# A change to a kernel

A Trainium2 kernel in Tile. Each change is traced through the code before it is run; then its result is given, and at the end why.

## The inputs

From the reference program:

~~~python
D_MODEL = 1024
BATCH = 1
SEQ = 512
DEPTH = 2
RET_HEADS = 4
RET_DK = 128
RET_DV = 128
RET_CHUNK = 128
ROPE_BASE = 10000.0
GDN_HEADS = 4
GDN_DK = 128
GDN_DV = 128
GDN_CHUNK = 64
SHORT_CONV = 4
RET_WIDTH = RET_HEADS * RET_DV
GDN_WIDTH = GDN_HEADS * GDN_DV
MIX0_OUT = RET_WIDTH + GDN_WIDTH
MIX0_SPLITS = (RET_HEADS * RET_DK, RET_HEADS * RET_DK, RET_WIDTH, RET_WIDTH,
               GDN_HEADS * GDN_DK, GDN_HEADS * GDN_DK, GDN_WIDTH, GDN_WIDTH,
               GDN_HEADS, GDN_HEADS)
MIX0_IN = sum(MIX0_SPLITS)
D_RNN = D_MODEL
LRU_BLOCKS = 8
LRU_BLOCK = D_RNN // LRU_BLOCKS
LRU_CONV = 4
LRU_C = 8.0
D_FF = ((8 * D_MODEL // 3 + 127) // 128) * 128
FFN_CONV = 3
EPS = 1e-6
N_EVEN = (DEPTH + 1) // 2
N_ODD = DEPTH // 2
HEAD_DIM = 64
BLK = 128
GRID_W = 64
WIN_HEADS = 4
WIN_KV_HEADS = 2
WINDOW = 128
MLA_HEADS = 4
MLA_Q_RANK = 256
MLA_KV_RANK = 128
MLA_NOPE = 64
MLA_ROPE = 32
MLA_V = 64
AX_HEADS = 4
AX_KV_HEADS = 2
DIFF_HEADS = 4
DIFF_QK = 32
DIFF_V = 64
def setup_inputs(seed=0):
    out = dict(first_inputs(seed))
    for name, value in second_inputs(seed + 1).items():
        if name != "x":
            out[name + "_2"] = value
    return out
def setup_inputs(seed=0):
    import zlib
    import numpy as np
    out = dict(_drawn_inputs(seed))
    spreads = {}
    factors = {'norm_ffn': 2.779,
     'gdn_out_gain': 5.445,
     'lru_b_a': 8.0,
     'lru_b_x': 8.0,
     'ffn_conv_b': 5.039,
     'norm_final': 2.689,
     'win_sink_2': 8.0,
     'mla_q_norm_2': 8.0,
     'mla_kv_norm_2': 8.0,
     'ax_q_norm_2': 8.0,
     'ax_k_norm_2': 8.0,
     'diff_lambda_2': 2.762,
     'diff_subln_2': 8.0}
    for name, (base, spread) in spreads.items():
        noise = np.random.default_rng([zlib.crc32(name.encode()), seed]).standard_normal(out[name].shape)
        drawn = base * np.exp(spread * noise) if base else spread * noise
        out[name] = __import__('jax').numpy.asarray(drawn.astype(out[name].dtype))
    for name, factor in factors.items():
        out[name] = (out[name] * factor).astype(out[name].dtype)
    return out
~~~

## The kernel

This version passes the check below. Parts that the changes do not touch are left out, as marked.

~~~python
import math
from contextlib import ExitStack, contextmanager, nullcontext
from itertools import cycle
import numpy as np
import concourse.bass as bass
import concourse.tile as tile
from concourse import mybir
F32 = mybir.dt.float32
F32R = mybir.dt.float32r
AF = mybir.ActivationFunctionType
ALU = mybir.AluOpType
AX = mybir.AxisListType
PSUM = bass.MemoryType.PSUM
P = 128
T = 512
D = 1024
KC = D // P
HALVES = (slice(0, T // 2), slice(T // 2, T))
NB = T // P
# ... lines 20 to 23 left out
EPS2 = 1e-5
ALPHA = 4.0 ** 0.25
NEG = -1e30
SLOPES = [2.0 ** -(k + 1.0) for k in range(8)]
class Packer:
    def __init__(self):
        self.parts, self.at, self.n = [], {}, 0
    def add(self, name, a):
        a = np.asarray(a, np.float32).reshape(P, -1)
        self.at[name] = (self.n, a.shape[1])
# ... lines 34 to 36 left out
        return np.ascontiguousarray(np.concatenate(self.parts, axis=1))
# ... lines 38 to 113 left out
def units_ft(w):
    k, n = w.shape
    return np.ascontiguousarray(w.reshape(k // P, P, n // P, P).transpose(2, 1, 0, 3)).reshape(n // P, P, k)
# ... lines 117 to 155 left out
def layout(i):
# ... lines 157 to 161 left out
    o["w0_ba"] = units_ft(np.concatenate([w[:, 4096:4104], np.zeros((D, 120), f)], axis=1))
    s = [w[:, k * 512 : (k + 1) * 512] for k in range(8)]
    o["w0_gdn"] = units_ft(np.concatenate([s[4], s[5], s[6]], axis=1))
    o["w0_ret"] = units_ft(np.concatenate([s[0], s[1], s[3], s[7]], axis=1))
    o["w0_v"] = units_ft(s[2])
    o["w0_out"] = units_ft(i["ret_gdn_w_out"][0])
    o["wl_in"] = units_ft(i["lru_w_in"][0])
    o["wl_a"] = np.ascontiguousarray(i["lru_w_a"][0].transpose(1, 0, 2)).reshape(1, P, D)
    o["wl_x"] = np.ascontiguousarray(i["lru_w_x"][0].transpose(1, 0, 2)).reshape(1, P, D)
    o["wl_out"] = units_ft(i["lru_w_out"][0])
    down = units_ft
    for l in range(2):
        o[f"wu{l}"] = units_ft(i["ffn_w_up"][l])
        o[f"wd{l}"] = down(i["ffn_w_down"][l])
        for s_ in range(2):
            o[f"wg{l}{s_}"] = units_ft(i["ffn_w_gu_2"][l, s_])
# ... lines 178 to 184 left out
        rsw = np.concatenate([rope[:, 16:], rope[:, :16]], axis=1)
        o[f"wi{l}"] = units_ft(
            np.concatenate(
# ... lines 188 to 191 left out
                axis=1,
            )
        )
        o[f"wv{l}"] = units_ft(np.concatenate([a[:, 384:], c[:, 384:], d[:, 512:]], axis=1))
        o[f"wx{l}"] = units_ft(np.concatenate([cq[h] for h in HP] + [c[:, 256:384]], axis=1))
        uq = i["mla_w_uq_2"][l]
        parts = []
        for h in range(4):
            m = uq[:, 96 * h : 96 * h + 96]
            parts += [m, m[:, 80:96], m[:, 64:80]]
        o[f"wuq{l}"] = units_tf(np.concatenate(parts, axis=1), 2)
        ukv = i["mla_w_ukv_2"][l]
        o[f"wuk{l}"] = np.ascontiguousarray(
            np.concatenate(
                [ukv[:, 128 * h : 128 * h + 64] for h in range(4)] + [ukv[:, 128 * h + 64 : 128 * h + 128] for h in range(4)],
                axis=1,
            )
        ).reshape(1, P, 512)
        wo = i["w_out_2"][l]
# ... lines 211 to 217 stand in the diff
    x = np.zeros((2, 64, 32, 16), np.float32)
    for c in range(2):
        for j in range(16):
            x[c, :, 16 * c + j, j] = 1.0
    o["cx"] = x.reshape(P, 512)
    o["cr"] = ret_consts().array()
    o["cd"] = ret_decays()
    o["ca"] = att_consts().array()
    return o
class Meta(dict):
    pass
# ... lines 229 to 238 left out
class Prog:
    def __init__(self, tc, I, ctx):
        self.tc, self.nc, self.I = tc, tc.nc, I
# ... lines 242 to 244 left out
        self.main = ctx.enter_context(tc.tile_pool(name="main", bufs=1))
        self.psa = ctx.enter_context(tc.tile_pool(name="psa", bufs=1, space=PSUM))
        vi = vec_index()
        self.vi = vi.at
        self.vecs = self.main.tile([P, vi.n], F32, tag="vecs", name="vecs")
        cb = base_consts()
        cbt = self.main.tile([P, cb.n], F32, tag="cb", name="cbt")
        self.ident = self.sl(cbt, cb, "ident")
        self.blk64 = self.sl(cbt, cb, "blk64")
        self.half2 = self.sl(cbt, cb, "half2")
        nc.sync.dma_start(self.vecs[:, :KC], I["vecs"][:, :KC])
        self.h = [self.main.tile([P, T], F32, tag="h", name=self.nm("h"), bufs=KC) for _ in range(KC)]
        nc.sync.dma_start(self.h[0], I["xT"][0:P, :])
        self.first = [self.weights(I["w0_ba"][0], KC)]
        for k in range(1, KC):
            nc.sync.dma_start(self.h[k], I["xT"][k * P : (k + 1) * P, :])
        self.first.append(self.weights(I["w0_gdn"][KC // 2], KC))
        nc.sync.dma_start(cbt, I["cb"])
        nc.sync.dma_start(self.vecs[:, KC:], I["vecs"][:, KC:])
        self.ones = self.main.tile([P, 1], F32, tag="ones", name="ones")
        nc.vector.memset(self.ones, 1.0)
        self.mean = self.main.tile([P, P], F32R, tag="mean", name="mean")
        self.mhalf = self.main.tile([P, 1], F32, tag="mhalf", name="mhalf")
# ... lines 268 to 271 left out
    def v(self, name, c=None):
        a, n = self.vi[name]
        if c is None:
            return self.vecs[:, a : a + n]
        return self.vecs[:, a + c : a + c + 1]
    def nm(self, s):
        self.uid += 1
        return f"{s}_{self.uid}"
    @contextmanager
    def phase(self, name, psum, **bufs):
        with ExitStack() as ctx:
            self.pool = ctx.enter_context(self.tc.tile_pool(name=name, bufs=1, reuse_waits="tile"))
            self.bufs = bufs
            if psum is not None:
                self.psum, self.around = psum, None
                self.psp = ctx.enter_context(self.tc.tile_pool(name=name + "_ps", bufs=1, space=PSUM, reuse_waits="tile"))
            yield self.pool
    def share(self, ctx):
        self.psum = {"acc": 2, "s": 2, "t": 2, "o": 1}
        self.psp = ctx.enter_context(self.tc.tile_pool(name="ps", bufs=1, space=PSUM, reuse_waits="tile"))
    def t(self, s="t", dt=F32, tag="e"):
        return self.pool.tile([P, T], dt, tag=tag, name=self.nm(s), bufs=self.bufs[tag])
    def n(self, s="n"):
        return self.norms.tile([P, T], F32, tag="n", name=self.nm(s))
    def bct(self):
        return self.main.tile([P, T], F32, tag="bc", name=self.nm("bc"), bufs=2)
    def sm(self, n, s="sm", shape=None):
        return self.main.tile(list(shape or (P, n)), F32, tag="sm", name=self.nm(s), bufs=24)
    def acc(self):
        return self.pt(tag=next(self.around) if self.around else "acc")
    def stp(self):
        return self.psa.tile([P, T], F32, tag="st", name=self.nm("st"), bufs=1)
    def pt(self, shape=(P, T), tag="s"):
        return self.psp.tile(list(shape), F32, tag=tag, name=self.nm("ps" + tag), bufs=self.psum[tag])
# ... lines 306 to 309 left out
    def load_split(self, src, n, pool=None):
        nc = self.nc
        raw = self.main.tile([P, 1024], F32, tag="wr", name=self.nm("wr"), bufs=3)
        if pool is None:
            hi = self.main.tile([P, 1024], F32R, tag="wh", name=self.nm("wh"), bufs=2)
            lo = self.main.tile([P, 1024], F32R, tag="wl", name=self.nm("wl"), bufs=2)
        else:
            hi = pool.tile([P, n], F32R, tag=self.nm("wh"), name=self.nm("wh"))
# ... lines 318 to 324 left out
    def split(self, src, hi, lo):
        nc = self.nc
        nc.scalar.activation(hi, src, AF.Copy)
        nc.vector.tensor_tensor(lo, src, hi.bitcast(F32), op=ALU.subtract)
    def xpair(self, tag="x"):
        if tag == "x":
            return (
                self.main.tile([P, T], F32R, tag="x", name=self.nm("xh"), bufs=16),
                self.main.tile([P, T], F32R, tag="x", name=self.nm("xl"), bufs=16),
            )
        return self.t("ph", F32R, tag), self.t("pl", F32R, tag)
    def mm3(self, ps, wh, wl, xh, xl, start, stop):
        nc = self.nc
        nc.tensor.matmul(ps, wh, xh, start=start, stop=False)
        nc.tensor.matmul(ps, wh, xl, start=False, stop=False)
        nc.tensor.matmul(ps, wl, xh, start=False, stop=stop)
    def weights(self, src, nk, tag=None):
# ... lines 342 to 348 left out
        for k0 in range(0, nk, 8):
            n = min(8, nk - k0)
            raw = self.main.tile([P, 1024], F32, tag="wr", name=self.nm("wr"), bufs=3)
            nc.sync.dma_start(raw[:, : n * P], src[:, k0 * P : (k0 + n) * P])
            for j0 in range(0, n, 4):
                m = min(4, n - j0)
                hi, lo = self.xpair(tag)
                self.split(raw[:, j0 * P : (j0 + m) * P], hi[:, : m * P], lo[:, : m * P])
                out += [(hi[:, k * P : (k + 1) * P], lo[:, k * P : (k + 1) * P]) for k in range(m)]
        return out
    def mac(self, W, X, cols=slice(0, T), tag=None, off=None):
        ps = self.pt(tag=tag) if tag else self.acc()
# ... lines 361 to 363 left out
        for k, (wh, wl) in enumerate(W):
            self.mm3(o, wh, wl, X[k][0][:, cols], X[k][1][:, cols], k == 0 and off is None, k == len(W) - 1)
        return ps
    def proj(self, src, X, nk=KC):
        return self.mac(self.weights(src, nk), X)
    def chunks(self, srcs, X, evac, group, lag=0):
        W = [self.weights(srcs[i], KC, None if i < 2 else "m") for i in range(group)]
        for cols in HALVES:
            for i in range(group):
                evac(i, self.mac(W[i], X, cols), cols)
                next(self.tail, None)
        for i, ps in self.lagged(srcs[group:], X, lag):
            evac(group + i, ps, slice(0, T))
    def rsq(self, out, src, scale, eps):
        nc = self.nc
        nc.vector.tensor_scalar(out, src, scale, eps, op0=ALU.mult, op1=ALU.add)
        self.invroot(out)
    def invroot(self, t):
        self.nc.gpsimd.tensor_tensor(t, t, self.mhalf[:, 0:1].to_broadcast(list(t.shape)), op=ALU.pow)
    def tok_sums(self, sqs):
        ps = self.stp()
        for tb in range(NB):
            for j, sq in enumerate(sqs):
                self.nc.tensor.matmul(
                    ps[:, tb : tb + 1], sq[:, tb * P : (tb + 1) * P], self.ones[:, 0:1], start=j == 0, stop=j == len(sqs) - 1
                )
        return ps
    def spread(self, rs, ps=None):
        ps = ps or self.stp()
        for j in range(rs.shape[1]):
            self.nc.tensor.transpose(ps[:, j * P : (j + 1) * P], rs[:, j : j + 1].to_broadcast([P, P]), self.ident)
        return ps
    def bcast(self, rs):
        ps = self.spread(rs)
        bc = self.bct()
        self.nc.scalar.copy(bc[:], ps[:])
        return bc
    def rms_in(self, h, gain, first=False):
        nc = self.nc
        X, tot = [], self.bct()
        sqs = [tot] + [self.main.tile([P, T], F32, tag="x", name=self.nm("sq"), bufs=16) for _ in range(KC - 2)] + [self.bct()]
# ... lines 405 to 411 stand in the diff
            if 0 < k < KC - 1:
                nc.gpsimd.tensor_tensor(tot[:], tot[:], sq[:], op=ALU.add)
            g = self.v(gain, k)
            nc.scalar.activation(hi[:], h[k][:], AF.Copy, scale=g)
            nc.vector.scalar_tensor_tensor(
                out=lo[:], in0=h[k][:], scalar=g, in1=hi[:].bitcast(F32), op0=ALU.mult, op1=ALU.subtract
            )
            if k == KC - 1:
                nc.scalar.activation(sq[:], h[k][:], AF.Square)
            X.append((hi, lo))
        def scale():
            ps = self.tok_sums((tot, sq))
            rs = self.sm(NB, "rs")
            self.rsq(rs[:], ps[:, :NB], 1.0 / D, EPS1)
            return self.bcast(rs[:])
        return X, scale
    def lagged(self, srcs, X, lag):
        made = []
        for i, src in enumerate(srcs):
            made.append((i, self.proj(src, X)))
            if len(made) > lag:
                yield made.pop(0)
        yield from made
    def conv_ffn(self, h, l):
        nc, I = self.nc, self.I
        X, scale = self.rms_in(h, f"norm_ffn{l}")
        bc = None
        for half in range(2):
            mid, c = [], []
            chs = [part * FC + j for j in range(half * HF, half * HF + HF) for part in range(2)]
            for i, ps in self.lagged([I[f"wu{l}"][ch] for ch in chs], X, 2 if half == 0 else 0):
                ch = chs[i]
                bc = bc if bc is not None else scale()
                u = self.t("u")
                nc.vector.tensor_tensor(u[:], ps[:], bc[:], op=ALU.mult)
                e = self.t("cv")
                nc.scalar.activation(e[:], u[:], AF.Identity, bias=self.v(f"fcb{l}", ch), scale=self.v(f"fcw{l}2", ch))
# ... lines 449 to 459 left out
                hi, lo = self.xpair("m")
# ... lines 461 to 465 left out
    def conv4(self, u, pre, ch, bias=None):
# ... lines 467 to 481 left out
    def lru_body(self, h, pool):
        nc, I = self.nc, self.I
# ... lines 484 to 495 left out
        X, scale = self.rms_in(h, "norm_mix1")
# ... lines 497 to 499 left out
        after = last = None
# ... lines 501 to 516 left out
        def decay(n):
            nonlocal after
            with self.tc.issue_after(last):
                for m in range(n - 4, n):
                    a, r, i = st[m]
                    nc.scalar.activation(a[:], r[:], AF.Exp, scale=cl[:, m : m + 1])
                    after = nc.scalar.activation(r[:], r[:], AF.Tanh, scale=cl[:, m : m + 1]).ins
# ... lines 524 to 527 left out
        bc = None
        for n in range(KC + 1):
            if n < KC:
                _, ps = next(xp)
                bc = bc if bc is not None else scale()
# ... lines 533 to 556 left out
        ys = []
# ... lines 558 to 567 left out
        for nb in range(KC):
            ps = self.proj(self.I[w][nb], ys)
            self.nc.vector.tensor_tensor(h[nb][:], ps[:], h[nb][:], op=ALU.add)
    def split_x(self, h):
        X = []
# ... lines 573 to 583 left out
    def out_norm(self, x, src, Y, c, l, s, late=2, out=None):
# ... lines 585 to 597 left out
        s1, s2 = None, None
        def square(k):
            nonlocal s2
            sq = self.n("sq")
# ... lines 602 to 606 left out
        for nb in range(E):
            put(nb, self.mac(self.weights(src(nb), nk), Y, off=off), slice(0, T))
            square(nb)
            s1 = self.total(s1, x[nb], nc.gpsimd if self.around else nc.vector)
        W = [self.weights(src(nb), nk, "m") for nb in range(E, KC)]
        X = [] if out is not None else [self.xpair() for _ in range(KC)]
        def products(cols, tags):
            n = cols.stop - cols.start
            sh = s1[:, cols]
            for i, nb in enumerate(range(E, KC)):
                put(nb, self.mac(W[i], Y, cols, tags and tags[i % 2], off), cols)
                xs = x[nb][:, cols]
                sq = self.n("sq")
# ... lines 620 to 626 left out
        def stats(cols, sums):
            tb = (cols.stop - cols.start) // P
# ... lines 629 to 647 left out
            bc = self.n("bc")
# ... lines 649 to 675 left out
        sums = products(HALVES[1], None if self.around else "st")
# ... lines 677 to 682 left out
    def swiglu(self, x, X, l, s, out=None, scale=None):
        bc = None
        nc, I = self.nc, self.I
        wg = I[f"wg{l}{s}"]
        for half in range(2):
            mid, sg = [], {}
            def evac(i, ps, cols):
                nonlocal bc
                j, n = i // 2, cols.stop - cols.start
                if scale is not None:
                    bc = bc if bc is not None else scale()
# ... lines 694 to 709 left out
            first = half == 0
# ... lines 711 to 723 left out
    def mixer0(self, h):
        bufs = dict(e=5, z=4, v=4, q=5, k=4, k2=4, qd=4, r=7, o=4, dm=1, w=4)
# ... lines 726 to 732 left out
        for tb in range(NB):
            q = slice(tb * P, (tb + 1) * P)
            self.nc.scalar.activation(out[:, q], x[:, q], AF.Copy, scale=c[:, tb : tb + 1])
    def trans4(self, src, dst, sl=None):
        for tb in range(NB):
            q = slice(tb * P, (tb + 1) * P)
            self.nc.tensor.transpose(dst[:, q], src[:, q], self.ident)
    def copy_act(self, src, s="cp", tag="e"):
# ... lines 741 to 743 left out
    def mixer0_body(self, h, pool):
        nc, I, tc = self.nc, self.I, self.tc
        X, scale = self.rms_in(h, "norm_mix0", first=True)
# ... lines 747 to 751 left out
        def project(hd, which, ps, ss, zt):
# ... lines 753 to 767 left out
            sq = self.t("sq")
            nc.scalar.activation(sq[:], pz[:], AF.Square)
            nc.vector.tensor_reduce(ss[:, which, :], self.v3(sq), axis=AX.X, op=ALU.add)
        ps, psk = (self.mac(w, X) for w in self.first)
        bc = scale()
# ... lines 773 to 775 left out
        for tb in range(NB):
# ... lines 777 to 849 left out
        def head(hd, ss, zt):
# ... lines 851 to 859 left out
            kn = self.t("kn", tag="q")
# ... lines 861 to 902 left out
            pd = self.pt()
# ... lines 904 to 914 left out
        for hd in range(4):
# ... lines 916 to 954 left out
        for hd in range(4):
# ... lines 956 to 994 left out
        for c in range(8):
            tb, s = c // 2, c % 2
# ... lines 997 to 1032 left out
        for hd in range(4):
            qk = []
# ... lines 1035 to 1052 left out
            s0, s1, s2 = (self.t("sT", tag="r") for _ in range(3))
# ... lines 1054 to 1071 left out
        ys = []
        for n in range(8):
            o = outs[n]
            ro = self.sm(NB, "ro")
            sq = self.t("sq")
# ... lines 1077 to 1083 left out
            sg = self.t("sg", tag="e")
# ... lines 1085 to 1097 left out
    def dram(self, name, shape):
        return self.nc.dram_tensor(name, list(shape), F32, kind="Internal").ap()
    def diff_consts(self):
        nc = self.nc
        self.lamt = []
        for l in range(2):
# ... lines 1104 to 1108 left out
            sm = self.sm(2)
            nc.vector.tensor_reduce(sm[:], pr[:], axis=AX.X, op=ALU.add)
            nc.scalar.activation(sm[:], sm[:], AF.Exp)
            nl = self.main.tile([P, 1], F32, tag=f"nl{l}", name=f"nl{l}")
            nc.vector.tensor_tensor(nl[:], sm[:, 1:2], sm[:, 0:1], op=ALU.subtract)
            nc.vector.tensor_scalar(nl[:], nl[:], lam_init, None, op0=ALU.subtract)
            sg = self.main.tile([P, 1], F32, tag=f"sg{l}", name=f"sg{l}")
            nc.vector.tensor_scalar(sg[:], self.v(f"subln{l}"), 1.0 - lam_init, None, op0=ALU.mult)
            self.lamt.append((nl, sg))
    def ca(self, name):
        return self.sl(self.catile, self.ak, name)
    def split_scaled(self, src, hi, lo, scale):
        nc = self.nc
        nc.scalar.activation(hi, src, AF.Copy, scale=scale)
        nc.vector.scalar_tensor_tensor(out=lo, in0=src, scalar=scale, in1=hi.bitcast(F32), op0=ALU.mult, op1=ALU.subtract)
    def values(self, src, pair, tag="acc"):
        nc = self.nc
        f = self.copy_act(src[:], "vf")
        pv = self.pt(tag=tag)
        self.trans4(f, pv)
        out = []
        for h in range(pair):
            x = self.pool.tile([P, NB, P], F32R, tag="v", name=self.nm("v"), bufs=self.bufs["v"])
            s = pv[:].rearrange("p (b c) -> p b c", b=NB)[:, :, 64 * h : 64 * h + 64]
            nc.scalar.activation(x[:, :, 0:64], s, AF.Copy)
            nc.vector.tensor_tensor(x[:, :, 64:128], s, x[:, :, 0:64].bitcast(F32), op=ALU.subtract)
            out.append(x)
        return out
    def scores(self, q, k, r, qb, k0, k1):
        ps = self.pt()
        qs = slice(qb * P, (qb + 1) * P)
        self.mm3(ps[:, : k1 - k0], q[0][r, qs], q[1][r, qs], k[0][r, k0:k1], k[1][r, k0:k1], True, True)
        return ps
    def softmax(self, p, ps, n, sums, dist=None, slope=1.0, sink=None):
        nc = self.nc
        st = self.main.tile([P, 2], F32, tag="ss", name=self.nm("ss"), bufs=24)
        if dist is None:
            nc.vector.tensor_reduce(st[:, 0:1], ps[:, :n], axis=AX.X, op=ALU.max, negate=True)
            nc.scalar.activation(p[:, :n], ps[:, :n], AF.Exp, bias=st[:, 0:1], accum_out=sums)
        else:
            nc.vector.tensor_tensor_reduce(
                out=p[:, :n], in0=ps[:, :n], in1=dist, scale=-slope, scalar=3e38, op0=ALU.add, op1=ALU.min, accum_out=st[:, 0:1]
            )
            if sink is not None:
                nc.vector.scalar_tensor_tensor(
                    out=st[:, 0:1], in0=sink, scalar=-1.0, in1=st[:, 0:1], op0=ALU.mult, op1=ALU.min
                )
            nc.scalar.activation(p[:, :n], p[:, :n], AF.Exp, bias=st[:, 0:1], scale=-1.0, accum_out=sums)
        if sink is not None:
# ... lines 1158 to 1166 stand in the diff
            q = slice(qbs[0] * P, (qbs[-1] + 1) * P)
            pt = self.pt(tag="t")
            for qb in qbs:
                t, k0 = ps[qb]
                nc.tensor.transpose(pt[:, qb * P : (qb + 1) * P], t[:, kb * P - k0 : (kb + 1) * P - k0], self.ident)
            hi, lo = self.xpair("pt")
            self.split(pt[:, q], hi[:, q], lo[:, q])
            f = q
            if band and kb == 0:
                nc.gpsimd.memset(hi[:, q.stop :].bitcast(F32), 0.0)
                f = slice(0, T)
            if kb == 0:
                nc.tensor.matmul(acc[:, f], v[:, kb, :], hi[:, f], start=True, stop=False)
# ... lines 1180 to 1204 stand in the diff
        if head:
            self.open.append((head, kw))
    def y(self):
        return self.t("y", tag="y")
    def split_y(self, y, tag):
        hi, lo = self.xpair(tag)
        self.split(y[:], hi[:], lo[:])
        return hi, lo
    def mixers(self, x, X, l):
        nc, I = self.nc, self.I
        wi, wv, wx = I[f"wi{l}"], I[f"wv{l}"], I[f"wx{l}"]
        self.ak = att_consts()
        self.catile = self.load_const(self.pool, "ca", self.ak)
        c = [self.y() for _ in range(3)]
        kr = self.t("kr")
        def evac(i, ps, cols):
            n = cols.stop - cols.start
            if i < 3:
                nc.scalar.copy(c[i][:, cols], ps[:, :n])
            else:
                nc.vector.tensor_tensor(kr[0:64, cols], ps[0:64, :n], self.ca("mlak")[0:64, cols], op=ALU.mult)
        self.chunks([wi[j] for j in range(4)], X, evac, 4)
        pr = self.acc()
# ... lines 1228 to 1233 stand in the diff
            nc.vector.tensor_tensor(lo[64:128, :], krot[64:128, :], hi[64:128, :].bitcast(F32), op=ALU.subtract)
        rs = self.sm(2 * NB, "rs")
        for g, (cs, n) in enumerate(((c[:2], 256.0), (c[2:], 128.0))):
            sqs = []
            for c_ in cs:
                sqs.append(self.t("sq"))
                nc.scalar.activation(sqs[-1][:], c_[:], AF.Square)
# ... lines 1241 to 1346 stand in the diff
            nc.scalar.activation(b[:], pt[:], AF.Square)
            rr = self.sm(8)
            nc.vector.tensor_reduce(rr[:], b[:].rearrange("p (g d) -> p g d", d=64), axis=AX.X, op=ALU.add)
            self.rsq(rr[:], rr[:], 1.0 / 64, EPS2)
            a = self.t("axt", tag="m")
            av = a[:].rearrange("p (g d) -> p g d", d=64)
            nc.vector.tensor_tensor(
                av, pt[:].rearrange("p (g d) -> p g d", d=64), rr[:].unsqueeze(2).to_broadcast([P, 8, 64]), op=ALU.mult
            )
            gain = self.v(f"axq{l}" if j < 2 else f"axk{l}")
            nc.vector.tensor_tensor(av, av, gain.unsqueeze(1).to_broadcast([P, 8, 64]), op=ALU.mult)
            for s in range(2):
                o5 = b[:].rearrange("p (t g z s d) -> p t g z s d", t=NB, g=2, z=2, s=2)[:, :, :, :, s, :]
                i5 = a[:].rearrange("p (t g z s d) -> p t g z s d", t=NB, g=2, z=2, s=2)[:, :, :, :, 1 - s, :]
                for z in range(2):
                    w5 = axs.rearrange("p t (z s d) -> p t z s d", z=2, s=2)[:, :, z, s, :]
                    nc.vector.tensor_tensor(
                        o5[:, :, :, z, :], i5[:, :, :, z, :], w5.unsqueeze(2).to_broadcast([P, NB, 2, 16]), op=ALU.mult
                    )
# ... lines 1366 to 1439 stand in the diff
    def ffn_phase(self, name):
        self.around = cycle(("acc", "acc", "s", "s", "t", "t", "o"))
# ... lines 1442 to 1448 stand in the diff
        h = p.h
        p.diff_consts()
        p.mixer0(h)
        with p.conv_phase("f0"):
            p.conv_ffn(h, 0)
        p.lru_mixer(h)
        with p.conv_phase("f1"):
            p.conv_ffn(h, 1)
        p.norms = ctx.enter_context(tc.tile_pool(name="norms", bufs=8, reuse_waits="tile"))
        p.share(ctx)
        for l in range(2):
            with p.ffn_phase(f"g{l}0"):
                if l == 0:
                    X, scale = p.rms_in(h, "norm_final")
                    X = p.swiglu(h, X, l, 0, scale=scale)
                else:
                    X = p.swiglu(h, X, l, 0)
            with p.att_phase(f"a{l}"):
                X = p.mixers(h, X, l)
            with p.ffn_phase(f"g{l}1"):
                X = p.swiglu(h, X, l, 1, out=out if l == 1 else None)
def kernel(**inputs):
# ... lines 1471 to 1474 left out
    I = {k: nc.dram_tensor(k, v.shape, F32, kind="ExternalInput").ap() for k, v in arrays.items()}
    out = nc.dram_tensor("outT", (D, T), F32, kind="ExternalOutput").ap()
    with tile.TileContext(nc) as tc:
        program(tc, I, out)
    r = run_bass_kernel_spmd(nc, [arrays], core_ids=[0])
    return np.ascontiguousarray(r.results[0]["outT"].T)[None]
~~~

## The check

Each version is built for the chip and then run in the instruction-level simulator with its race detector on. The run must end, and the outputs must be finite and agree with the reference within bounds. A version can fail by a data race, a semaphore race, a deadlock, NaN or inf, wrong values, a read of memory that it has not written, or a refusal by the build. The simulator fills memory that was never written with NaN and refuses most reads of bytes that still belong to an earlier tile. Tile gives a tile its slot at its first write; tiles of one tag take their slots in the order in which the code first writes them, while other ready work may be reordered; a deadlock over slots is found when the kernel is built.

## Change 1, to the kernel above

~~~diff
--- before.py
+++ after.py
@@ -211,7 +211,7 @@
         oa, ob, oc, od = (wo[256 * k : 256 * k + 256] for k in range(4))
         def rows(m):
             return [m[64 * h : 64 * h + 64] for h in HP]
-        o[f"wo{l}"] = units_ft(np.concatenate([ob, od] + rows(oc) + rows(oa), axis=0))
+        o[f"wo{l}"] = units_ft(np.concatenate([ob] + rows(oc) + [od] + rows(oa), axis=0))
     o["vecs"] = pack_vecs(i).array()
     o["cb"] = base_consts().array()
     o["cg"] = gdn_consts().array()
@@ -405,7 +405,7 @@
         for k in range(KC):
             hi, lo = self.xpair()
             sq = sqs[k]
-            if first and k in (2,3,4,5,6):
+            if first and k in (3, 5):
                 nc.vector.tensor_tensor(sq[:], h[k][:], h[k][:], op=ALU.mult)
             elif k < KC - 1:
                 nc.scalar.activation(sq[:], h[k][:], AF.Square)
@@ -1158,9 +1158,10 @@
             nc.scalar.activation(st[:, 1:2], sink, AF.Exp, bias=st[:, 0:1])
             nc.vector.tensor_tensor(sums, sums, st[:, 1:2], op=ALU.add)
     def sums(self):
-        return self.main.tile([P, NB], F32, tag="su", name=self.nm("su"), bufs=8)
+        return self.main.tile([P, 2, NB], F32, tag="su", name=self.nm("su"), bufs=6)
     def pv(self, ps, su, v, y, slot, band=False):
         nc = self.nc
+        v = v[0][v[1]]
         acc = self.pt(tag="o")
         for kb in range(NB):
             qbs = range(max(0, kb - 1), min(NB, kb + 2)) if band else range(NB)
@@ -1180,25 +1181,28 @@
             nc.tensor.matmul(acc[0:64, q], v[:, kb, 0:64], lo[:, q], start=False, stop=False)
             if kb > 0:
                 nc.tensor.matmul(acc[:, q], v[:, kb, :], hi[:, q], start=False, stop=kb == NB - 1)
-        nc.vector.reciprocal(su[:], su[:])
-        bc = self.pt(tag="t")
-        for qb in range(NB):
-            nc.tensor.transpose(
-                bc[0:64, qb * P : (qb + 1) * P], su[:, qb : qb + 1].to_broadcast([P, 64]), self.ident
-            )
         t = self.t("fold", tag="pt")
         nc.scalar.copy(t[0:64, :], acc[64:128, :])
-        nc.vector.tensor_tensor(t[0:64, :], acc[0:64, :], t[0:64, :], op=ALU.add)
-        nc.vector.tensor_tensor(y[64 * slot : 64 * slot + 64, :], t[0:64, :], bc[0:64, :], op=ALU.mult)
-    def dense_head(self, q, k, r, v, y, slot):
-        ps, su = [], self.sums()
+        nc.vector.tensor_tensor(y[64 * slot : 64 * slot + 64, :], acc[0:64, :], t[0:64, :], op=ALU.add)
+        if slot == 1:
+            nc.vector.reciprocal(su[:], su[:])
+            rb = self.t("rb", tag="pt")
+            nc.scalar.activation(
+                rb[:].rearrange("p (b h d) -> p h b d", h=2, b=NB), su[:].unsqueeze(3).to_broadcast([P, 2, NB, 64]), AF.Copy
+            )
+            bc = self.pt(tag="t")
+            self.trans4(rb, bc)
+            nc.vector.tensor_tensor(y[:], y[:], bc[:], op=ALU.mult)
+    def dense_head(self, q, k, r, v, y, slot, su):
+        ps = []
         for qb in range(NB):
             s = self.scores(q, k, r, qb, 0, T)
             p = self.n("p")
-            self.softmax(p, s, T, su[:, qb : qb + 1])
+            self.softmax(p, s, T, su[:, slot, qb : qb + 1])
             ps.append((p, 0))
         self.after(ps, su, v, y, slot)
     def after(self, *head, **kw):
+        next(self.fillers, None)
         if self.open:
             a, k = self.open.pop()
             self.pv(*a, **k)
@@ -1228,6 +1232,7 @@
         nc.tensor.matmul(pr[:], self.ca("sel")[0:64, :], kr[0:64, :], start=True, stop=True)
         krot = self.y()
         nc.scalar.copy(krot[:], pr[:])
+        cn = [self.xpair("m") for _ in range(3)]
         ks = [self.xpair("m") for _ in range(4)]
         for hi, lo in ks:
             nc.scalar.activation(hi[64:128, :], krot[64:128, :], AF.Copy)
@@ -1241,106 +1246,62 @@
             ps = self.tok_sums(sqs)
             self.rsq(rs[:, NB * g : NB * g + NB], ps[:, :NB], 1.0 / n, EPS2)
         bcs = [self.bcast(rs[:, NB * g : NB * g + NB]) for g in range(2)]
-        cn = []
         for j in range(3):
             g = self.v(f"mqn{l}", j) if j < 2 else self.v(f"mkn{l}", 0)
             nc.vector.scalar_tensor_tensor(
                 out=c[j][:], in0=c[j][:], scalar=g, in1=bcs[j // 2][:], op0=ALU.mult, op1=ALU.mult
             )
-            hi, lo = self.xpair("d")
-            self.split(c[j][:], hi[:], lo[:])
-            cn.append((hi, lo))
-        pd = self.proj(wv[2], X)
+            self.split(c[j][:], cn[j][0][:], cn[j][1][:])
+        pa = self.proj(wv[1], X)
         wkh, wkl = self.load_split(I[f"wuk{l}"][0], 512)
         wqh, wql = self.load_split(I[f"wuq{l}"][0], 1024)
-        self.around = cycle(("acc", "acc", "s", "s"))
-        qs, vs, vd = [], [], []
-        for pair in range(2):
-            ps = self.acc()
-            s = slice(pair * P, (pair + 1) * P)
-            self.mm3(ps[:], wkh[:, s], wkl[:, s], cn[2][0][:], cn[2][1][:], True, True)
-            for j in range(2):
-                hi, lo = ks[2 * pair + j]
-                t = ps
-                if j:
-                    t = self.t("kn")
-                    nc.scalar.activation(t[0:64, :], ps[64:128, :], AF.Copy)
-                nc.scalar.activation(hi[0:64, :], t[0:64, :], AF.Copy)
-                nc.vector.tensor_tensor(lo[0:64, :], t[0:64, :], hi[0:64, :].bitcast(F32), op=ALU.subtract)
-            for hd in (2 * pair, 2 * pair + 1):
-                ps = self.acc()
-                for k in range(2):
-                    s = slice(k * 512 + hd * P, k * 512 + (hd + 1) * P)
-                    self.mm3(ps[:], wqh[:, s], wql[:, s], cn[k][0][:], cn[k][1][:], k == 0, k == 1)
-                q = self.t("q")
-                nc.vector.tensor_tensor(q[:], ps[:], self.ca("mlaq"), op=ALU.mult)
-                hi, lo = self.xpair("m")
-                self.split(q[:], hi[:], lo[:])
-                qs.append((hi, lo))
-            if pair == 0:
-                vd += self.values(pd, 2, "t")
-            ps = self.acc()
-            s = slice(256 + pair * P, 256 + (pair + 1) * P)
-            self.mm3(ps[:], wkh[:, s], wkl[:, s], cn[2][0][:], cn[2][1][:], True, True)
-            vs += self.values(ps, 2, "t")
-        self.around = None
-        ys = []
-        for pair in range(2):
-            y = self.y()
-            for j in range(2):
-                hd = 2 * pair + j
-                self.dense_head(qs[hd], ks[hd], slice(0, P), vs[hd], y, j)
-            ys.append(y)
         nl, sg = self.lamt[l]
-        for pair in range(2):
-            if pair:
-                vd += self.values(self.proj(wv[3], X), 2)
-            q, k = self.xpair("d"), self.xpair("d")
+        q3, k3, ax, vd, qw, vw, ys = {}, {}, {}, [], {}, [], []
+        Y1 = [None] * 4
+        axc, axs = (self.ca(n).rearrange("p (b d) -> p b d", b=NB) for n in ("axc", "axs"))
+        wo = I[f"wo{l}"]
+        def stack(src, order, name):
+            out = [self.t(name, F32R, "m") for _ in range(4)]
+            for b in range(4):
+                for a, i in enumerate(order):
+                    nc.sync.dma_start(
+                        out[b][32 * a : 32 * a + 32, :].bitcast(F32), src[i][32 * b : 32 * b + 32, :].bitcast(F32)
+                    )
+            return out
+        def diff_q(pair):
+            q = self.xpair("m")
             ps = self.proj(wi[4 + pair], X)
             self.split_scaled(ps[:], q[0][:], q[1][:], self.ca(f"dsc{pair}"))
+            q3[pair] = stack(q, (0, 0, 1), "q3")
+        def diff_k(pair):
+            k = self.xpair("m")
             ps = self.proj(wi[6 + pair], X)
             self.split(ps[:], k[0][:], k[1][:])
-            q3 = [self.t("q3", F32R, "m") for _ in range(4)]
-            k3 = [self.t("k3", F32R, "m") for _ in range(4)]
-            for b in range(4):
-                r = slice(32 * b, 32 * b + 32)
-                for a, (i, j) in enumerate(((0, 0), (0, 1), (1, 0))):
-                    o = slice(32 * a, 32 * a + 32)
-                    nc.sync.dma_start(q3[b][o, :].bitcast(F32), q[i][r, :].bitcast(F32))
-                    nc.sync.dma_start(k3[b][o, :].bitcast(F32), k[j][r, :].bitcast(F32))
-            q, k = q3, k3
-            y = self.y()
-            for jj in range(2):
-                ps, su, su1 = [], self.sums(), self.sums()
-                for qb in range(NB):
-                    b0 = 384 - P * qb
-                    pm, col = [], slice(qb, qb + 1)
-                    for m in range(2):
-                        b = 2 * jj + m
-                        s = self.pt()
-                        nc.tensor.matmul(s[:], q[b][0:96, qb * P : (qb + 1) * P], k[b][0:96, :], start=True, stop=True)
-                        p = self.t("p1", tag="p1") if m else self.n("p")
-                        bias = self.ca("ali")[:, b0 : b0 + T]
-                        self.softmax(p, s, T, (su1 if m else su)[:, col], bias, SLOPES[4 + 2 * pair + jj])
-                        pm.append(p)
-                    p0, p1 = pm
-                    nc.vector.reciprocal(su1[:, col], su1[:, col])
-                    nc.vector.scalar_tensor_tensor(
-                        out=su1[:, col], in0=su1[:, col], scalar=nl[:, 0:1], in1=su[:, col], op0=ALU.mult, op1=ALU.mult
-                    )
-                    nc.vector.scalar_tensor_tensor(
-                        out=p0[:], in0=p1[:], scalar=su1[:, col], in1=p0[:], op0=ALU.mult, op1=ALU.add
-                    )
-                    ps.append((p0, 0))
-                self.after(ps, su, vd[2 * pair + jj], y, jj)
-            ys.append(y)
-        self.after()
-        va = self.values(self.proj(wv[1], X), 2)
-        axc, axs = (self.ca(n).rearrange("p (b d) -> p b d", b=NB) for n in ("axc", "axs"))
-        qk = []
-        for j in range(3):
+            k3[pair] = stack(k, (0, 1, 0), "k3")
+        def diff_norm(n):
+            y = ys[n]
+            sq = self.t("sq")
+            nc.scalar.activation(sq[:], y[:], AF.Square)
+            yield
+            ps = self.stp()
+            for tb in range(NB):
+                nc.tensor.matmul(
+                    ps[:, 2 * tb : 2 * tb + 2], sq[:, tb * P : (tb + 1) * P], self.half2, start=True, stop=True
+                )
+            rs = self.sm(2 * NB, "rs")
+            self.rsq(rs[:], ps[:, : 2 * NB], 1.0 / 64.0, EPS2)
+            rb = self.t("rb")
+            nc.vector.tensor_copy(
+                rb[:].rearrange("p (g d) -> p g d", d=64), rs[:].unsqueeze(2).to_broadcast([P, 2 * NB, 64])
+            )
+            yield
+            ps = self.stp()
+            self.trans4(rb, ps)
+            nc.vector.scalar_tensor_tensor(out=y[:], in0=y[:], scalar=sg[:, 0:1], in1=ps[:], op0=ALU.mult, op1=ALU.mult)
+        def axial(j):
             ps = self.proj(wx[j], X)
             f = self.copy_act(ps[:], "axf")
+            yield
             pt = self.stp()
             self.trans4(f, pt)
             b = self.t("axb", tag="m")
@@ -1366,74 +1327,169 @@
             a4 = a[:].rearrange("p (t g d) -> p t g d", t=NB, g=2)
             nc.vector.tensor_tensor(a4, a4, axc.unsqueeze(2).to_broadcast([P, NB, 2, 64]), op=ALU.mult)
             nc.vector.tensor_tensor(a[:], a[:], b[:], op=ALU.add)
+            yield
             pt = self.stp()
             self.trans4(a, pt)
-            hi, lo = self.xpair("m")
+            ax[j] = hi, lo = self.xpair("m")
             if j < 2:
                 self.split_scaled(pt[:], hi[:], lo[:], 0.125)
             else:
                 self.split(pt[:], hi[:], lo[:])
-            qk.append((hi, lo))
-        vw = self.values(self.proj(wv[0], X), 2)
-        qw = []
-        for j in range(2):
+        def window(j):
             ps = self.proj(wi[8 + j], X)
-            hi, lo = self.xpair("m")
-            self.split_scaled(ps[:], hi[:], lo[:], self.ca(f"wsc{j}"))
-            qw.append((hi, lo))
-        ps = self.proj(wi[10], X)
-        kw = self.xpair("m")
-        self.split(ps[:], kw[0][:], kw[1][:])
-        for y in ys[2:]:
-            sq = self.t("sq")
-            nc.scalar.activation(sq[:], y[:], AF.Square)
-            ps = self.stp()
-            for tb in range(NB):
-                nc.tensor.matmul(
-                    ps[:, 2 * tb : 2 * tb + 2], sq[:, tb * P : (tb + 1) * P], self.half2, start=True, stop=True
-                )
-            rs = self.sm(2 * NB, "rs")
-            self.rsq(rs[:], ps[:, : 2 * NB], 1.0 / 64.0, EPS2)
-            rb = self.t("rb")
-            nc.vector.tensor_copy(
-                rb[:].rearrange("p (g d) -> p g d", d=64), rs[:].unsqueeze(2).to_broadcast([P, 2 * NB, 64])
-            )
-            ps = self.stp()
-            self.trans4(rb, ps)
-            nc.vector.scalar_tensor_tensor(out=y[:], in0=y[:], scalar=sg[:, 0:1], in1=ps[:], op0=ALU.mult, op1=ALU.mult)
-        for j in range(2):
-            y = self.y()
-            for kv in range(2):
-                self.dense_head(qk[j], qk[2], slice(64 * kv, 64 * kv + 64), va[kv], y, kv)
-            ys.append(y)
-            if j == 0:
-                Y1 = [self.split_y(y_, "d") for y_ in ys[:4]]
-                ys = ys[4:]
-        for j in range(2):
-            y = self.y()
-            for kv in range(2):
-                hd = 2 * kv + j
-                r = slice(64 * kv, 64 * kv + 64)
-                ps, su = [], self.sums()
-                for qb in range(NB):
-                    k0, k1 = max(0, qb - 1) * P, min(NB, qb + 2) * P
-                    n = k1 - k0
-                    s = self.scores(qw[j], kw, r, qb, k0, k1)
-                    b0 = k0 - (qb - 1) * P
-                    p = self.n("p")
-                    bias = self.ca("win")[:, b0 : b0 + n]
-                    self.softmax(p, s, n, su[:, qb : qb + 1], bias, SLOPES[hd], self.v(f"sink{l}", hd))
-                    ps.append((p, k0))
-                self.after(ps, su, vw[kv], y, kv, band=True)
-            ys.append(y)
-        self.after()
-        wo = I[f"wo{l}"]
-        for nb in range(KC):
+            qw[j] = hi, lo = self.xpair("m")
+            if j < 2:
+                self.split_scaled(ps[:], hi[:], lo[:], self.ca(f"wsc{j}"))
+            else:
+                self.split(ps[:], hi[:], lo[:])
+        def wo_first(nb):
             ps = self.proj(wo[nb][:, : 4 * P], Y1, 4)
             nc.vector.scalar_tensor_tensor(
                 out=x[nb][:], in0=ps[:], scalar=1.0 / ALPHA, in1=x[nb][:], op0=ALU.mult, op1=ALU.add
             )
-        Y2 = [self.split_y(y, "m") for y in ys]
+        a2, a0, a1 = axial(2), axial(0), axial(1)
+        def fill():
+            next(a2, None)
+            next(a0)
+            yield
+            next(a0)
+            next(a1)
+            yield
+            next(a0, None)
+            next(a1)
+            yield
+            next(a1, None)
+            yield
+            diff_k(0)
+            yield
+            Y1[:2] = [self.split_y(y, "m") for y in ys[:2]]
+            diff_q(0)
+            yield
+            ps = self.proj(wv[2], X)
+            yield
+            vd.extend(self.values(ps, 2, "t"))
+            diff_k(1)
+            yield
+            diff_q(1)
+            ps = self.proj(wv[3], X)
+            yield
+            vd.extend(self.values(ps, 2, "t"))
+            window(0)
+            yield
+            window(2)
+            Y1[2:] = [self.split_y(y, "m") for y in ys[2:4]]
+            yield
+            window(1)
+            ps = self.proj(wv[0], X)
+            yield
+            vw.extend(self.values(ps, 2, "t"))
+            n0, n1 = diff_norm(4), diff_norm(5)
+            next(n0)
+            wo_first(0)
+            yield
+            next(n0)
+            next(n1)
+            wo_first(1)
+            yield
+            next(n0, None)
+            next(n1)
+            wo_first(2)
+            yield
+            next(n1, None)
+            wo_first(3)
+            yield
+        self.around = cycle(("acc", "acc", "s", "s"))
+        qs, vs, va = [], [], []
+        for pair in range(2):
+            ps = self.acc()
+            s = slice(pair * P, (pair + 1) * P)
+            self.mm3(ps[:], wkh[:, s], wkl[:, s], cn[2][0][:], cn[2][1][:], True, True)
+            for j in range(2):
+                hi, lo = ks[2 * pair + j]
+                t = ps
+                if j:
+                    t = self.t("kn")
+                    nc.scalar.activation(t[0:64, :], ps[64:128, :], AF.Copy)
+                nc.scalar.activation(hi[0:64, :], t[0:64, :], AF.Copy)
+                nc.vector.tensor_tensor(lo[0:64, :], t[0:64, :], hi[0:64, :].bitcast(F32), op=ALU.subtract)
+            for hd in (2 * pair, 2 * pair + 1):
+                ps = self.acc()
+                for k in range(2):
+                    s = slice(k * 512 + hd * P, k * 512 + (hd + 1) * P)
+                    self.mm3(ps[:], wqh[:, s], wql[:, s], cn[k][0][:], cn[k][1][:], k == 0, k == 1)
+                q = self.t("q")
+                nc.vector.tensor_tensor(q[:], ps[:], self.ca("mlaq"), op=ALU.mult)
+                hi, lo = self.xpair("m")
+                self.split(q[:], hi[:], lo[:])
+                qs.append((hi, lo))
+            if pair == 0:
+                va += self.values(pa, 2, "t")
+            next(a2)
+            ps = self.acc()
+            s = slice(256 + pair * P, 256 + (pair + 1) * P)
+            self.mm3(ps[:], wkh[:, s], wkl[:, s], cn[2][0][:], cn[2][1][:], True, True)
+            vs += self.values(ps, 2, "t")
+        self.around = None
+        self.fillers = fill()
+        for pair in range(2):
+            y, su = self.y(), self.sums()
+            ys.append(y)
+            for j in range(2):
+                hd = 2 * pair + j
+                self.dense_head(qs[hd], ks[hd], slice(0, P), (vs, hd), y, j, su)
+        for j in range(2):
+            y, su = self.y(), self.sums()
+            ys.append(y)
+            for kv in range(2):
+                self.dense_head(ax[j], ax[2], slice(64 * kv, 64 * kv + 64), (va, kv), y, kv, su)
+        for pair in range(2):
+            q, k = q3[pair], k3[pair]
+            y, su, su1 = self.y(), self.sums(), self.sums()
+            ys.append(y)
+            for jj in range(2):
+                ps = []
+                for qb in range(NB):
+                    b0 = 384 - P * qb
+                    pm, s0, s1 = [], su[:, jj, qb : qb + 1], su1[:, jj, qb : qb + 1]
+                    for m in range(2):
+                        b = 2 * jj + m
+                        s = self.pt()
+                        nc.tensor.matmul(s[:], q[b][0:96, qb * P : (qb + 1) * P], k[b][0:96, :], start=True, stop=True)
+                        p = self.t("p1", tag="p1") if m else self.n("p")
+                        bias = self.ca("ali")[:, b0 : b0 + T]
+                        self.softmax(p, s, T, s1 if m else s0, bias, SLOPES[4 + 2 * pair + jj])
+                        pm.append(p)
+                    p0, p1 = pm
+                    nc.vector.reciprocal(s1, s1)
+                    nc.vector.scalar_tensor_tensor(
+                        out=s1, in0=s1, scalar=nl[:, 0:1], in1=s0, op0=ALU.mult, op1=ALU.mult
+                    )
+                    nc.vector.scalar_tensor_tensor(
+                        out=p0[:], in0=p1[:], scalar=s1, in1=p0[:], op0=ALU.mult, op1=ALU.add
+                    )
+                    ps.append((p0, 0))
+                self.after(ps, su, (vd, 2 * pair + jj), y, jj)
+        for j in range(2):
+            y, su = self.y(), self.sums()
+            ys.append(y)
+            for kv in range(2):
+                hd = 2 * kv + j
+                r = slice(64 * kv, 64 * kv + 64)
+                ps = []
+                for qb in range(NB):
+                    k0, k1 = max(0, qb - 1) * P, min(NB, qb + 2) * P
+                    n = k1 - k0
+                    s = self.scores(qw[j], qw[2], r, qb, k0, k1)
+                    b0 = k0 - (qb - 1) * P
+                    p = self.n("p")
+                    bias = self.ca("win")[:, b0 : b0 + n]
+                    self.softmax(p, s, n, su[:, kv, qb : qb + 1], bias, SLOPES[hd], self.v(f"sink{l}", hd))
+                    ps.append((p, k0))
+                self.after(ps, su, (vw, kv), y, kv, band=True)
+        self.after()
+        for nb in range(4, KC):
+            wo_first(nb)
+        Y2 = [self.split_y(y, "m") for y in ys[4:]]
         return self.out_norm(x, lambda nb: wo[nb][:, 4 * P :], Y2, 1.0 / ALPHA, l, 1, late=4)
     def conv_phase(self, name):
         return self.phase(name, {"acc": 7}, m=30, e=12)
@@ -1442,7 +1498,7 @@
         return self.phase(name, None, m=38, e=6)
     def att_phase(self, name):
         self.around = None
-        return self.phase(name, None, m=16, d=8, v=8, pt=4, e=5, y=4, p1=1)
+        return self.phase(name, None, m=24, v=8, pt=4, e=5, y=4, p1=1)
 def program(tc, I, out):
     with ExitStack() as ctx:
         p = Prog(tc, I, ctx)
~~~

### Trace

1. The hunks in order.
- Layout: the rows of `wo{l}` go from ob, od, oc, oa to ob, oc, od, oa.
- `rms_in`: squares for k in 2, 4, 6 move from `nc.vector` to `nc.scalar` when `first`.
- `sums`: shape `[P, 2, NB]`, tag `su`, 6 bufs.
- `pv`: takes `v` as (list, index), adds the halves into y, and normalises both slots once at `slot == 1` through `rb` (tag `pt`) and a tag `t` bank.
- `dense_head`/`after`: `su` is passed in; `next(self.fillers, None)` is added.
- `mixers`: `cn` moves to tag `m`; `pa = self.proj(wv[1], X)` stands before the two `load_split` calls; diff, axial, window and `wo_first` work becomes generators; `next(a2)` sits in the pair loop.
- `att_phase`: m=24, tag `d` removed.

2. Row order. `ys` is now MLA, MLA, axial, axial, diff, diff, window, window. `Y1` takes 0..3 against `wo[nb][:, : 4 * P]`, which is ob then oc; `Y2` takes 4..7, od then oa. Both agree. In `rms_in` only the engine of a square changes, and `elif k < KC - 1` writes k=2, 4, 6.

3. Does the joint normalisation land on the right rows? `rb` column b*128 + h*64 + d holds 1/su[token, h, b]. `trans4` turns block b, so `bc[h*64+d, b*128+token]` is that value, matching y's partition 64*slot+d. Both halves of `su` are filled by the time `pv` of the slot 1 head runs. The closing multiply has one PSUM input, `bc`. The copy has three free dims on either side, with a stride of 0 on the input. Correct.

4. Filler timing. With heads numbered 1..16, `pv` of head k runs in call k+1, after that call's filler.
- Calls 1 to 4 complete `ax[2]`, `ax[0]`, `ax[1]`; head 5 reads after call 4.
- Call 6 splits ys[0:2]; `pv` of head 4 was in call 5.
- `k3[0]`/`q3[0]` come in calls 5 and 6, used by head 9; `k3[1]`/`q3[1]` in 8 and 9, used by head 11.
- `vd` grows in 8 and 10, read in 10 and 12.
- Call 11 splits ys[2:4], after `pv` of head 8 in call 9.
- `qw` is filled in 10, 11, 12, head 13 follows; `vw` in 13, read in 14.
- `next(n0)` is in 13 (ys[4] complete in 11); `next(n1)` first in 14 (ys[5] complete in 13).
Every name exists before its first read.

5. Slots of `y`, `v`, `su`, `m`. The y tiles run c0, c1, c2, krot, ys0..3, ys4..7 on 4 slots; ys4 is first written in call 10, and ys0 was split in call 6. `v`: 6 tiles at the pair loop's end, 8 in call 8; then va and vs free up before vd2 and vd3. `su`: at most 4 live of 6. `m` in pair 1: ks 8, qs 8, cn at most 6 and axial b, a: 24, and cn[0], cn[1] are already finished by then. These hold.

6. Slots of `wh`/`wl`. `load_split` without a pool takes `tag="wh"... bufs=2` and `tag="wl"... bufs=2`. `wkh, wkl = self.load_split(I[f"wuk{l}"][0], 512)` takes one of each, and `wqh, wql = self.load_split(I[f"wuq{l}"][0], 1024)` takes the other. Their last readers are in pair 1: the K product, heads 2 and 3, and the V product at `256 + pair * P`. Does anything inside the loop need a third?

7. Yes, by appearance: `next(a2)` in pair 0 runs `ps = self.proj(wx[j], X)`, which calls `self.weights(src, nk)` with tag None. The handling of None (lines 342 to 348) is left out. What the printed lines show: `xpair(None)` would look up `self.bufs[None]`, which no phase defines, so None has its own branch; tag `x` has 16 slots, all held by X's eight pairs; `chunks` gives None to exactly two weights (`None if i < 2 else "m"`), the number of `wh` slots. So None points to `load_split` and `wh`/`wl`. The previous code calls no `proj` between the two `load_split` calls and the end of its pair loop.

8. Could reordering let pair 1 run first and free a slot? The PSUM cycle is acc, acc, s, s. Pair 0: K acc, q0 acc, q1 s, a2 s, V acc. Pair 1: K acc, q2 s, q3 s, V acc.
- Freeing `wqh` needs q2 and q3. Both are tag `s` tiles whose first write follows a2's tag `s` tile. That tile is written by the matmul that waits for the third `wh`. Blocked.
- Freeing `wkh` needs V of pair 1. Tag `e` order puts a2's `axf` before the `vf` of V0 and before the `kn` of K1. `axf` reads a2's product, so V0 and K1 are never fully evacuated and hold both `acc` slots. V1 cannot take a bank. Blocked.

9. So a2's weight split waits for a `wh` slot. That slot waits for pair 1's matmuls, and those wait, by the first-write order of `s`, `acc` and `e`, for a2's product. No schedule breaks the cycle. In pair 0 both loaded matrices are live on the first trip, whatever the data.

10. Remaining places. Tag `pt` serves a pair, `fold` and `rb` in turn on 4 slots. The `ps` carried over a yield in calls 7, 9 and 12 holds one of two `acc` banks, and the heads between use `s`, `t` and `o`. `stp` is read within its own segment each time. The stacked DMAs cover partitions 0..95, and the matmul reads `[0:96]`. Nothing here fails sooner.

11. Forecast. The values, row order and filler timing look sound. The only serious finding is the third `wh`/`wl` request while `wuk` and `wuq` are both still needed, a slot cycle found when the kernel is built, before any value is computed. The residual doubt is the unprinted None branch of `weights`.

Verdict before the run: it deadlocks (chance of passing: 10 in 100).

### Result

The version deadlocked.

~~~text
DeadlockException: Deadlock detected!
Tile wh_2282_12923 (needed by I-12926, InstActivation from kernel.py::322) is waiting for a slot of tag 'wh' of pool 'main' (bufs=2); all of that tag's slots are held by wh_2262_12860, wh_2265_12866.
Tile wr_2449_13505 (needed by I-13508, InstDMACopy from kernel.py::319) is waiting for a slot of tag 'wr' of pool 'main' (bufs=3); all of that tag's slots are held by wr_2281_12922, wr_2327_13090, wr_2348_13177.
Tile psacc_2305_13030 (needed by I-13031, InstMatmult from kernel.py::338) is waiting for a slot of tag 'acc' of pool 'ps' (bufs=2); all of that tag's slots are held by psacc_2286_12957, psacc_2291_12974.
If the tiles on a line above must be live at the same time, raise bufs= for their tag or give some of them another tag.
  line 1533, in kernel: with tile.TileContext(nc) as tc:
~~~

## Trying a fix

Steps 6 to 9 found this: `wh_2282_12923` is the weight split of `a2`; `wh_2262_12860` and `wh_2265_12866` are `wuk` and `wuq`; `psacc_2305_13030` is pair 1's V product. A repair must run `a2`'s projection before both `load_split` calls, since `bufs=2` suits everything else.

~~~diff
--- before.py
+++ after.py
@@ -1254,6 +1254,4 @@
             self.split(c[j][:], cn[j][0][:], cn[j][1][:])
         pa = self.proj(wv[1], X)
-        wkh, wkl = self.load_split(I[f"wuk{l}"][0], 512)
-        wqh, wql = self.load_split(I[f"wuq{l}"][0], 1024)
         nl, sg = self.lamt[l]
         q3, k3, ax, vd, qw, vw, ys = {}, {}, {}, [], {}, [], []
@@ -1349,4 +1347,7 @@
             )
         a2, a0, a1 = axial(2), axial(0), axial(1)
+        next(a2)
+        wkh, wkl = self.load_split(I[f"wuk{l}"][0], 512)
+        wqh, wql = self.load_split(I[f"wuq{l}"][0], 1024)
         def fill():
             next(a2, None)
@@ -1425,5 +1426,6 @@
             if pair == 0:
                 va += self.values(pa, 2, "t")
-            next(a2)
+            if pair:
+                next(a2)
             ps = self.acc()
             s = slice(256 + pair * P, 256 + (pair + 1) * P)
~~~

The projections of `pa` and `a2` finish with their `wh` slots before `wuk` and `wuq` need them, and the pair loop requests no third. `a2` still transposes in pair 1, so tag `m` peaks at 24 of 24. Its `axf` holds one of five `e` slots longer, and the PSUM cycle becomes K acc, q acc, q s, V s, while `pa` keeps one `acc` bank until its evacuation. Tag `m`, without slack, is the main remaining risk. Chance of passing: 85 in 100.

The patched version passed the check.

The run confirms that taking `a2`'s projection ahead of both loads cures the fault; the version was not run on a chip. "A repair must" is too strong: a start of `a2` after the pair loop also keeps a third `wh` request out of it. Nor is tag `m` full in pair 1: `cn[0]` and `cn[1]` are finished when `axb` is first written, as step 5 says, so at most 20 of the 24 slots are then in use. The patch takes that projection out of pair 0; its later steps stay. The pass tests the other hunks only together.

## Why change 1 failed

Tiles of one tag are first written in the order of the code, as the statement of the check says, and tag `wh` has two slots. A third `wh` request between the two loads and their last readers needs one of those slots, and here, by the first-write order of `s`, `acc` and `e`, those readers wait on its product. Before the change, `pd = self.proj(wv[2], X)` stood ahead of both `load_split` calls and the old pair loop called no `proj`, so tag `wh` had no third request there.

On a chip. The build stops while the instructions are being ordered, so no program exists and nothing reaches a chip.

The trace in hindsight. The forecast was right. Steps 6 to 9 decided it. Step 7 inferred the None branch of `weights`, whose lines are left out, and the message settles that the request is for a third tile of tag `wh`. Step 8 is confirmed too: V0 and K1 hold the `acc` slots, and V1 is waiting.

The failing version stopped at the build, before any value was computed. The patched version ran and passed, so the row order, joint normalisation and filler timing of steps 2 to 4 held in the simulator, and the slots of step 5 sufficed with `a2`'s first step moved.

To carry over. When a request for a tag is moved between the first write of long-lived tiles of that tag and their last use, count the slots of the tag. Then follow the first-write order of the other tags to see whether the last use can still go first.
